# A change to a kernel

A Trainium2 kernel in Tile. Each change is traced through the code before it is run; then its result is given, and at the end why.

## The inputs

From the reference program:

~~~python
D_MODEL = 1024
BATCH = 1
SEQ = 512
DEPTH = 1
PLE_DIM = 256
EPS = 1e-6
N_HEADS_MLA = 8
QK_NOPE_DIM = 64
QK_ROPE_DIM = 32
QK_HEAD_DIM = QK_NOPE_DIM + QK_ROPE_DIM
V_HEAD_DIM = 64
Q_LORA_RANK = 768
KV_LORA_RANK = 256
MLA_WIDTH = N_HEADS_MLA * V_HEAD_DIM
ROPE_BASE = 10000.0
Q_BLOCK = 128
HYENA_WIDTH = 512
FILTER_EMB_DIM = 33
FILTER_ORDER = 64
DECAY_TARGET = 1e-2
FAST_DECAY_PCT = 0.3
SLOW_DECAY_PCT = 1.5
MIX_WIDTH = MLA_WIDTH + HYENA_WIDTH
IN_PROJ_WIDTH = Q_LORA_RANK + KV_LORA_RANK + QK_ROPE_DIM + 3 * HYENA_WIDTH
D_FF = 2816
kernel_name = "hybrid_mla_hyena_convffn_ple_block"
_first_inputs = setup_inputs
_narrow_inputs = setup_inputs
~~~

The reference program's inputs, by name, type and shape:

~~~text
x: float32 [1, 512, 1024]
p: float32 [1, 1, 512, 256]
norm_mix: float32 [1, 1024]
w_in: float32 [1, 1024, 2592]
short_conv_w: float32 [1, 3, 1536]
short_conv_b: float32 [1, 1536]
q_norm: float32 [1, 768]
w_uq: float32 [1, 768, 768]
kv_norm: float32 [1, 256]
w_ukv: float32 [1, 256, 1024]
qk_norm_q: float32 [1, 96]
qk_norm_k: float32 [1, 96]
filt_w1: float32 [1, 33, 64]
filt_b1: float32 [1, 64]
filt_w2: float32 [1, 64, 64]
filt_b2: float32 [1, 64]
filt_w3: float32 [1, 64, 64]
filt_b3: float32 [1, 64]
filt_w_out: float32 [1, 64, 1024]
filt_freq: float32 [1, 64]
hyena_bias: float32 [1, 512]
out_norm_attn: float32 [1, 512]
out_norm_hyena: float32 [1, 512]
w_out: float32 [1, 1024, 1024]
norm_ffn: float32 [1, 1024]
w_up: float32 [1, 1024, 5632]
ffn_conv_w: float32 [1, 3, 5632]
ffn_conv_b: float32 [1, 5632]
w_down: float32 [1, 2816, 1024]
w_ple: float32 [1, 256, 1024]
w_ple_gate: float32 [1, 1024, 1024]
ple_norm: float32 [1, 1024]
~~~

## The kernel

This version passes the check below. Parts that the changes do not touch are left out, as marked.

~~~python
from contextlib import ExitStack
import numpy as np
import concourse.bass as bass
import concourse.tile as tile
from concourse import mybir
from concourse._compat import with_exitstack
F32 = mybir.dt.float32
F32R = mybir.dt.float32r
AF = mybir.ActivationFunctionType
ALU = mybir.AluOpType
AX = mybir.AxisListType
PSUM = bass.MemoryType.PSUM
P = 128
T = 512
EPS = 1e-6
NH = 8
NFF = 22
PARAMS = [
    ("g_mix", 8), ("g_q", 6), ("g_kv", 2), ("cw", 36), ("cb", 12),
    ("gq_n", 1), ("gq_r", 1), ("gk_n", 1), ("gk_r", 1), ("hb", 4),
    ("g_oa", 4), ("g_oh", 4), ("g_ffn", 8), ("fw", 132), ("fb", 44),
    ("g_ple", 8), ("b1", 1), ("b2", 1), ("b3", 1), ("freq", 1),
# ... lines 23 to 32 left out
C3 = float(np.float32(TWO_PI - C1 - C2))
MAGIC = 12582912.0
PI_LO = 3.1415925
@with_exitstack
def tile_encoder_block(
    ctx: ExitStack,
    tc: tile.TileContext,
    xT, pT, params, w_in, w_uq, w_ukn, w_ukv, w_out, w_up, w_down, w_ple, w_gate,
    fw123, fw_out, c_z, c_dec, c_rope, c_id, c_sel, c_selT, c_dft, outT,
):
    nc = tc.nc
    V, S, G, PE, SP = nc.vector, nc.scalar, nc.gpsimd, nc.tensor, nc.sync
    const = ctx.enter_context(tc.tile_pool(name="const", bufs=1))
    apool = ctx.enter_context(tc.tile_pool(name="apool", bufs=16))
    wpool = ctx.enter_context(tc.tile_pool(name="wpool", bufs=2))
    gpool = ctx.enter_context(tc.tile_pool(name="gpool", bufs=20))
    xpool = ctx.enter_context(tc.tile_pool(name="xpool", bufs=8))
    psm = ctx.enter_context(tc.tile_pool(name="psm", bufs=4, space=PSUM))
    psx = ctx.enter_context(tc.tile_pool(name="psx", bufs=4, space=PSUM))
    def mm_ps():
        return psm.tile([P, T], F32, tag="mm", name="mm")
    def ax_ps():
        return psx.tile([P, T], F32, tag="ax", name="ax")
    def atile(dt=F32R):
        return apool.tile([P, T], dt, tag="a", name="a")
    def gtile(dt=F32R):
        return gpool.tile([P, T], dt, tag="g", name="g")
    def f32(ap):
        return ap.bitcast(F32)
    def split(hi, lo, src, g=None):
        if g is None:
            S.activation(hi, src, AF.Copy)
            V.tensor_tensor(lo, src, f32(hi), op=ALU.subtract)
        else:
            S.activation(hi, src, AF.Copy, scale=g)
            V.scalar_tensor_tensor(lo, src, g, f32(hi), op0=ALU.mult, op1=ALU.subtract)
    def wload(src, n=1024):
        raw = wpool.tile([P, 1024], F32, tag="wr", name="wr", bufs=3)
        SP.dma_start(raw[:, :n], src)
        hi = wpool.tile([P, 1024], F32R, tag="wh", name="wh")
        lo = wpool.tile([P, 1024], F32R, tag="wl", name="wl")
        split(hi[:, :n], lo[:, :n], raw[:, :n])
        return hi, lo
    def mms(out, pairs, start=True, stop=True):
        n = len(pairs)
# ... lines 78 to 88 stand in the diff
            for k in range(ks)
        ]
    par = const.tile([P, NPAR], F32, tag="par", name="par")
    SP.dma_start(par, params)
    def pcol(name, i=0, p0=0, p1=P):
        return par[p0:p1, POFF[name] + i : POFF[name] + i + 1]
    ident = const.tile([P, P], F32, tag="ident", name="ident")
    ones = const.tile([P, P], F32, tag="ones", name="ones")
    G.memset(ones, 1.0)
    def newton(out, v, w, p=P):
        S.activation(out, v, AF.Ln)
        S.activation(out, out, AF.Exp, scale=-0.5)
        V.scalar_tensor_tensor(w, v, -0.5, out, op0=ALU.mult, op1=ALU.mult)
        V.tensor_tensor(w, w, out, op=ALU.mult)
        V.scalar_tensor_tensor(out, w, 1.5, out, op0=ALU.add, op1=ALU.mult)
    def rms_bcast(out, ssq, n, tmp):
        ps = ax_ps()
        PE.matmul(ps, ones, ssq, start=True, stop=True)
        v, w = tmp(), tmp()
        V.tensor_scalar(v, ps, 1.0 / n, EPS, op0=ALU.mult, op1=ALU.add)
        newton(out, v, w)
    S.preload_act_table_set("natural_log_exp_and_others")
    p0 = ExitStack()
# ... lines 112 to 117 stand in the diff
    zc = fs.tile([64, T], F32, tag="zc", name="zc")
# ... lines 119 to 157 stand in the diff
        a, n = tmp(), tmp()
        V.tensor_scalar(a, ps, pcol(bcol), pcol("freq"), op0=ALU.add, op1=ALU.mult)
        V.tensor_scalar(n, a, 1.0 / TWO_PI, MAGIC, op0=ALU.mult, op1=ALU.add)
        V.tensor_scalar(n, n, MAGIC, None, op0=ALU.subtract)
        V.scalar_tensor_tensor(a, n, -C1, a, op0=ALU.mult, op1=ALU.add)
        V.scalar_tensor_tensor(a, n, -C2, a, op0=ALU.mult, op1=ALU.add)
        V.scalar_tensor_tensor(a, n, -C3, a, op0=ALU.mult, op1=ALU.add)
        V.tensor_scalar(a, a, PI_LO, -PI_LO, op0=ALU.min, op1=ALU.max)
# ... lines 166 to 296 stand in the diff
        for c in range(4):
            PE.transpose(ps[:, c * P : (c + 1) * P], uu[c][:, b // 2, (b % 2) * P : (b % 2 + 1) * P], ident)
# ... lines 299 to 337 stand in the diff
            uc, us, hc, hs_ = U["c" + q], U["s" + q], H["c" + q, kt], H["s" + q, kt]
            t1, t2 = tmp(), tmp()
            G.tensor_tensor(t1, us, hs_, op=ALU.mult)
            G.tensor_tensor(t2, uc, hs_, op=ALU.mult)
            V.tensor_tensor(uc, uc, hc, op=ALU.mult)
            V.tensor_tensor(uc, uc, t1, op=ALU.subtract)
            V.tensor_tensor(us, us, hc, op=ALU.mult)
            V.tensor_tensor(us, us, t2, op=ALU.add)
            yv += [uc, us]
        yc, ys, yc2, ys2 = yv
        cmb = {}
        for nm, a, b, op in (("ce", yc, yc2, ALU.add), ("se", ys, ys2, ALU.subtract), ("co", yc, yc2, ALU.subtract), ("so", ys, ys2, ALU.add)):
            t = tmp()
            G.tensor_tensor(t, a, b, op=op)
            h, l = atile(), atile()
# ... lines 353 to 367 stand in the diff
    V.scalar_tensor_tensor(v, psq[0:8, :], 1.0 / 768, w, op0=ALU.mult, op1=ALU.mult)
    V.tensor_scalar(v, v, 1.0, EPS, op0=ALU.mult, op1=ALU.add)
    newton(sq8, v, w)
# ... lines 371 to 376 stand in the diff
        mms(ps, prod3(wtiles(w, 6), zq))
        sq = tmp()
        S.activation(sq, ps, AF.Square)
        PE.matmul(ssq_ps[0:8, :], sel[:, m * 8 : (m + 1) * 8], sq, start=m == 0, stop=m == 5)
        q = gtile(F32)
        if m < 4:
            S.activation(q, ps, AF.Copy, scale=pcol("gq_n"))
        else:
            t = tmp()
# ... lines 386 to 403 stand in the diff
    PE.matmul(ssk_ps[0:8, :], sel[:, 48:56], pesq, start=True, stop=False)
    for j in range(4):
        ps = mm_ps()
        mms(ps, prod3(wtiles(wk, 2, j * 256), ck))
        sq = tmp()
        S.activation(sq, ps, AF.Square)
        PE.matmul(ssk_ps[0:8, :], sel[:, j * 8 : (j + 1) * 8], sq, start=False, stop=j == 3)
# ... lines 411 to 432 stand in the diff
        ps = mm_ps()
        l = [tuple(c[x][:, t * P : (t + 1) * P] for x in range(2)) for c in ck]
        r = [tuple(wv[x][:, i * T : (i + 1) * T] for x in range(2)) for i in range(2)]
        mms(ps, prod3(l, r))
        a = gtile().rearrange("p (h d) -> p h d", h=4)
        b = gtile().rearrange("p (h d) -> p h d", h=4)
        for half, tt in ((0, a), (1, b)):
# ... lines 440 to 446 stand in the diff
        for pr, o in (("e", 0), ("o", 256)):
            l, r = [], []
            for kt in range(2):
                for cs in "cs":
                    l.append(tuple(Y[kt][cs + pr][x][:, c * P : (c + 1) * P] for x in range(2)))
                    r.append(tuple(idft[cs + pr, x][:, kt, :] for x in range(2)))
            mms(ps[:, o : o + 256], prod3(l, r))
        t = tmp()
        V.scalar_tensor_tensor(t, uu[c].rearrange("p a b -> p (a b)"), pcol("hb", c), ps, op0=ALU.mult, op1=ALU.add)
        V.tensor_tensor(
            x0[c].rearrange("p (n two) -> p n two", two=2),
            x0[c].rearrange("p (n two) -> p n two", two=2),
            t.rearrange("p (two n) -> p n two", two=2),
# ... lines 460 to 482 stand in the diff
        if m % 2 == 0:
            wcur[half] = wload(w_out[half, m // 2])
        ps = mm_ps()
        mms(ps, prod3(wtiles(wcur[half], 4, (m % 2) * T), rhs))
        t = tmp1()
        V.tensor_tensor(t, ps, R, op=ALU.mult)
        return t
    def hyena_out(m):
        t = out_half(m, 1, yh, Rh)
        xt = xpool.tile([P, T], F32, tag="x", name="x")
# ... lines 493 to 567 stand in the diff
            sq = tmp1()
            S.activation(sq, xm[m], AF.Square)
            G.tensor_tensor(acc6, acc6, sq, op=ALU.add)
        a, b = atile(), atile()
        split(a, b, xm[m], pcol("g_ffn", m))
        xg.append((a, b))
    R2 = const.tile([P, T], F32, tag="R1", name="R2")
    rms_bcast(R2, acc6, 1024, tmp1)
    p1.close()
    fp = ctx.enter_context(tc.tile_pool(name="fp", bufs=1, reuse_waits="tile"))
    def tf():
        return fp.tile([P, T], F32, tag="f", name="f", bufs=8)
    def tt4():
        return fp.tile([P, T], F32, tag="t", name="t", bufs=2)
    hid = []
    for f in range(NFF):
        cc = []
        for s in range(2):
            m = 2 * f + s
            w = wload(w_up[m])
            ps = mm_ps() if s == 0 else ax_ps()
            mms(ps, prod3(wtiles(w, 8), xg))
            z, c = tf(), tf()
            V.tensor_tensor(z, ps, R2, op=ALU.mult)
            conv(c, z, "fw", "fb", m)
            cc.append(c)
        S.activation(cc[0], cc[0], AF.Silu)
        G.tensor_tensor(cc[1], cc[0], cc[1], op=ALU.mult)
        if f < 10:
            a, b = gtile(), gtile()
        else:
            a = fp.tile([P, T], F32R, tag="h", name="h", bufs=24)
            b = fp.tile([P, T], F32R, tag="h", name="h", bufs=24)
        S.activation(a, cc[1], AF.Copy)
        G.tensor_tensor(b, cc[1], f32(a), op=ALU.subtract)
        hid.append((a, b))
    ptr = wpool.tile([P, 1024], F32, tag="wr", name="wr", bufs=3)
    x2 = []
    for m in range(8):
        ps = mm_ps()
        o = 0
        for ci, nk in enumerate((8, 8, 6)):
            w = wload(w_down[m][:, o * P : (o + nk) * P], nk * P)
            mms(ps, prod3(wtiles(w, nk), hid[o : o + nk]), start=ci == 0, stop=ci == 2)
            o += nk
        V.tensor_tensor(xm[m], xm[m], ps, op=ALU.add)
        a, b = atile(), atile()
        split(a, b, xm[m])
        x2.append((a, b))
    SP.dma_start(ptr, pT)
    ph = []
    ph_t, pl_t = fp.tile([P, 1024], F32R, tag="ph", name="ph"), fp.tile([P, 1024], F32R, tag="pl", name="pl")
    split(ph_t, pl_t, ptr)
    ph = [(ph_t[:, i * T : (i + 1) * T], pl_t[:, i * T : (i + 1) * T]) for i in range(2)]
    ev = []
    for m in range(8):
        if m % 4 == 0:
            w = wload(w_ple[m // 4])
        ps = ax_ps()
        mms(ps, prod3(wtiles(w, 2, (m % 4) * 256), ph))
        e = tf()
        S.activation(e, ps, AF.Copy)
        if m == 0:
            acc7 = fp.tile([P, T], F32, tag="acc7", name="acc7")
            S.activation(acc7, ps, AF.Square)
        else:
            sq = tt4()
            S.activation(sq, ps, AF.Square)
            G.tensor_tensor(acc7, acc7, sq, op=ALU.add)
        ev.append(e)
    Re = const.tile([P, T], F32, tag="R1", name="Re")
    rms_bcast(Re, acc7, 1024, tt4)
    for m in range(8):
        V.scalar_tensor_tensor(ev[m], ev[m], pcol("g_ple", m), Re, op0=ALU.mult, op1=ALU.mult)
    for m in range(8):
        w = wload(w_gate[m])
        ps = mm_ps()
        mms(ps, prod3(wtiles(w, 8), x2))
        t = tt4()
        S.activation(t, ps, AF.Sigmoid)
        V.tensor_tensor(t, t, ev[m], op=ALU.mult)
        V.tensor_tensor(t, t, xm[m], op=ALU.add)
        SP.dma_start(outT[m], t)
# ... lines 651 to 655 left out
def _shape_constants():
# ... lines 657 to 662 left out
    z = np.concatenate([t[:, None].astype(np.float64), np.cos(ang), -np.sin(ang)], axis=-1)
    zc = np.zeros((64, T), f)
    zc[0:33] = z[order].T.astype(f)
    lo, hi = np.log(1e-2) / 0.3, np.log(1e-2) / 1.5
    deltas = np.abs(np.linspace(lo, hi, 512, dtype=f))
    dec = np.exp((-t[:, None] * deltas[None, :]).astype(f).astype(np.float64)) / 512.0
    dec = dec[order].reshape(4, P, 512).astype(f)
# ... lines 670 to 672 left out
    rope = np.zeros((P, 2, T), f)
    for g in range(4):
        rope[g * 32 : g * 32 + 16, 0] = c
        rope[g * 32 + 16 : g * 32 + 32, 0] = c
        rope[g * 32 : g * 32 + 16, 1] = -s
        rope[g * 32 + 16 : g * 32 + 32, 1] = s
    sel = np.zeros((P, 56), f)
    selT = np.zeros((40, 6, P), f)
    for j in range(4):
        for i in range(2):
            sel[i * 64 : (i + 1) * 64, j * 8 + 2 * j + i] = 1
            for b in (0, 32):
                selT[b + 2 * j + i, j, i * 64 : (i + 1) * 64] = 1
    for g in range(2):
        for i in range(4):
            sel[i * 32 : (i + 1) * 32, (4 + g) * 8 + 4 * g + i] = 1
            for b in (0, 32):
                selT[b + 4 * g + i, 4 + g, i * 32 : (i + 1) * 32] = 1
# ... lines 691 to 694 left out
    ce, se = np.cos(np.outer(ne, th)), np.sin(np.outer(ne, th))
    co, so = np.cos(np.outer(no, th)), np.sin(np.outer(no, th))
    mats = []
    for m in (ce, se, co, so, ce.T, se.T):
        h = _r11(m)
        l = _r11(m - h)
        for v in (h, l):
            mats.append(v.reshape(2, P, 256).transpose(1, 0, 2))
    dft = np.stack(mats).astype(f)
    ident = np.eye(P, dtype=f)
    return dict(c_z=zc, c_dec=dec, c_rope=rope, c_id=ident, c_sel=sel, c_selT=selT, c_dft=dft)
def _layout(d):
# ... lines 707 to 718 left out
    for c in range(4):
        hy_m.append(c * P + r(P))
# ... lines 721 to 734 left out
    out["xT"] = x.reshape(4, 2, P, T).transpose(0, 2, 1, 3).reshape(4, P, 1024)
    out["pT"] = a["p"][0, 0].T.reshape(2, P, T).transpose(1, 0, 2).reshape(P, 1024)
    out["w_in"] = mk(a["w_in"][0], 8, in_sel)
# ... lines 738 to 741 left out
        [mk(wo[g * 512 : (g + 1) * 512], 4, nat).reshape(4, 2, P, 512).transpose(0, 2, 1, 3).reshape(4, P, 1024) for g in range(2)]
    )
    out["w_up"] = mk(a["w_up"][0], 8, up_sel)
    out["w_down"] = mk(a["w_down"][0], 22, nat)
    out["w_ple"] = mk(a["w_ple"][0], 2, nat).reshape(2, 4, P, 256).transpose(0, 2, 1, 3).reshape(2, P, 1024)
    out["w_gate"] = mk(a["w_ple_gate"][0], 8, nat)
    fw = np.zeros((64, 3, 2, 64), np.float32)
    fw[0:33, 0] = a["filt_w1"][0][:, None, :]
    fw[:, 1] = a["filt_w2"][0][:, None, :]
    fw[:, 2] = a["filt_w3"][0][:, None, :]
    out["fw123"] = fw.reshape(64, 384)
    out["fw_out"] = np.concatenate([a["filt_w_out"][0]] * 2, axis=0)
    def conv_cols(w, sel):
        return np.concatenate([w[:, c].T for c in sel], axis=1)
    cw, cb = a["short_conv_w"][0], a["short_conv_b"][0]
    fcw, fcb = a["ffn_conv_w"][0], a["ffn_conv_b"][0]
    gq, gk = a["qk_norm_q"][0], a["qk_norm_k"][0]
    dup = lambda v: np.tile(v, 2)[:, None]
    pv = {
        "g_mix": cols(a["norm_mix"][0], 8), "g_q": cols(a["q_norm"][0], 6), "g_kv": cols(a["kv_norm"][0], 2),
        "cw": conv_cols(cw, hy_m), "cb": np.stack([cb[c] for c in hy_m], 1),
        "gq_n": np.tile(gq[:64], 2)[:, None], "gq_r": np.tile(gq[64:], 4)[:, None],
        "gk_n": np.tile(gk[:64], 2)[:, None], "gk_r": np.tile(gk[64:], 4)[:, None],
        "hb": cols(a["hyena_bias"][0], 4), "g_oa": cols(a["out_norm_attn"][0], 4),
        "g_oh": cols(a["out_norm_hyena"][0], 4), "g_ffn": cols(a["norm_ffn"][0], 8),
        "fw": conv_cols(fcw, up_sel), "fb": np.stack([fcb[c] for c in up_sel], 1),
        "g_ple": cols(a["ple_norm"][0], 8),
        "b1": dup(a["filt_b1"][0]), "b2": dup(a["filt_b2"][0]), "b3": dup(a["filt_b3"][0]),
        "freq": dup(a["filt_freq"][0]),
    }
    out["params"] = np.concatenate([pv[n] for n, _ in PARAMS], axis=1)
    out.update(_shape_constants())
    return {k: np.ascontiguousarray(v) for k, v in out.items()}
_NAMES = [
    "xT", "pT", "params", "w_in", "w_uq", "w_ukn", "w_ukv", "w_out", "w_up", "w_down", "w_ple", "w_gate",
    "fw123", "fw_out", "c_z", "c_dec", "c_rope", "c_id", "c_sel", "c_selT", "c_dft",
]
def kernel(**inputs):
    import concourse.bacc as _bacc
    from concourse.bass_utils import run_bass_kernel_spmd as _run
    data = _layout(inputs)
    nc = _bacc.Bacc("TRN2", target_bir_lowering=False, num_devices=1)
    arrays, args = {}, []
    for name in _NAMES:
        a = data[name]
# ... lines 787 to 793 stand in the diff
    return np.ascontiguousarray(got.T).reshape(1, T, 1024)
~~~

## The check

Each version is built for the chip and then run in the instruction-level simulator with its race detector on. The run must end, and the outputs must be finite and agree with the reference within bounds. A version can fail by a data race, a semaphore race, a deadlock, NaN or inf, wrong values, a read of memory that it has not written, or a refusal by the build. The simulator fills memory that was never written with NaN and refuses most reads of bytes that still belong to an earlier tile. Tile gives a tile its slot at its first write; tiles of one tag take their slots in the order in which the code first writes them, while other ready work may be reordered; a deadlock over slots is found when the kernel is built.

## Change 1, to the kernel above

~~~diff
--- before.py
+++ after.py
@@ -78,11 +78,7 @@
         for i, (l, r) in enumerate(pairs):
             PE.matmul(out, l, r, start=start and i == 0, stop=stop and i == n - 1)
     def prod3(l, r):
-        return (
-            [(a[0], b[0]) for a, b in zip(l, r)]
-            + [(a[0], b[1]) for a, b in zip(l, r)]
-            + [(a[1], b[0]) for a, b in zip(l, r)]
-        )
+        return [(a[i], b[j]) for a, b in zip(l, r) for i, j in ((0, 0), (0, 1), (1, 0))]
     def wtiles(w, ks, base=0):
         return [
             (w[0][:, base + k * P : base + (k + 1) * P], w[1][:, base + k * P : base + (k + 1) * P])
@@ -112,6 +108,42 @@
     ft = p0.enter_context(tc.tile_pool(name="ft", bufs=1, reuse_waits="tile"))
     def tmp():
         return ft.tile([P, T], F32, tag="t", name="t", bufs=8)
+    def single(name, shape=(P, T), dt=F32):
+        return ft.tile(list(shape), dt, tag=name, name=name)
+    w0 = wload(w_in[0])
+    xraw = []
+    for k in range(8):
+        t = xpool.tile([P, T], F32, tag="x", name="x")
+        SP.dma_start(t, xT[k // 2][:, (k % 2) * T : (k % 2 + 1) * T])
+        xraw.append(t)
+    xs = []
+    for k in range(8):
+        h, l = atile(), atile()
+        split(h, l, xraw[k], pcol("g_mix", k))
+        xs.append((h, l))
+    tmp()
+    accx, accy = single("accx"), single("accy")
+    dft = {(nm, j): single(f"dft{nm}{j}", (P, 2, 256), F32R) for nm in ("ce", "se", "co", "so") for j in range(2)}
+    uu = [single(f"uu{c}", (P, 2, 256)) for c in range(4)]
+    x0 = [single(f"x0{c}") for c in range(4)]
+    ck = [(single(f"ckh{i}", dt=F32R), single(f"ckl{i}", dt=F32R)) for i in range(2)]
+    pesq, kpe = single("pesq"), single("kpe")
+    R1 = const.tile([P, T], F32, tag="R1", name="R1")
+    def in_gemm(m):
+        w = w0 if m == 0 else wload(w_in[m])
+        ps = mm_ps()
+        mms(ps, prod3(wtiles(w, 8), xs))
+        return ps
+    kv_ps = [in_gemm(0)]
+    for k in range(8):
+        if k == 0:
+            S.activation(accx, xraw[k], AF.Square)
+        else:
+            sq = tmp()
+            S.activation(sq, xraw[k], AF.Square)
+            last = G.tensor_tensor(accx, accx, sq, op=ALU.add)
+    rms_bcast(R1, accx, 1024, tmp)
+    kv_ps.append(in_gemm(1))
     p00 = ExitStack()
     fs = p00.enter_context(tc.tile_pool(name="fs", bufs=1))
     fws = fs.tile([64, 384], F32, tag="fws", name="fws")
@@ -119,39 +151,46 @@
     SP.dma_start(zc, c_z)
     SP.dma_start(fws, fw123)
     fwo = fs.tile([P, 1024], F32, tag="fwo", name="fwo")
-    xh, xl = [], []
-    acc = ft.tile([P, T], F32, tag="accx", name="accx")
-    for c in range(4):
-        raw = wpool.tile([P, 1024], F32, tag="wr", name="wr", bufs=3)
-        SP.dma_start(raw, xT[c])
-        for j in range(2):
-            k = 2 * c + j
-            src = raw[:, j * T : (j + 1) * T]
-            h, l = atile(), atile()
-            split(h, l, src, pcol("g_mix", k))
-            xh.append(h)
-            xl.append(l)
-            if k == 0:
-                S.activation(acc, src, AF.Square)
-            else:
-                sq = tmp()
-                S.activation(sq, src, AF.Square)
-                G.tensor_tensor(acc, acc, sq, op=ALU.add)
-    xs = list(zip(xh, xl))
     SP.dma_start(fwo, fw_out)
+    rope = const.tile([P, 2, T], F32, tag="rope", name="rope")
+    SP.dma_start(rope, c_rope)
     SP.dma_start(ident, c_id)
     sel = const.tile([P, 56], F32, tag="sel", name="sel")
     SP.dma_start(sel, c_sel)
-    rope = const.tile([P, 2, T], F32, tag="rope", name="rope")
-    SP.dma_start(rope, c_rope)
     selT = const.tile([40, 6, P], F32R, tag="selT", name="selT")
-    G.dma_start(selT, c_selT)
-    dft = {}
-    for i, nm in enumerate(("ce", "se", "co", "so")):
-        for j in range(2):
-            t = ft.tile([P, 2, 256], F32R, tag=f"dft{nm}{j}", name=f"dft{nm}{j}")
-            G.dma_start(t, c_dft[2 * i + j])
-            dft[nm, j] = t
+    with tc.issue_after(last.ins):
+        for i, nm in enumerate(("ce", "se", "co", "so")):
+            for j in range(2):
+                G.dma_start(dft[nm, j], c_dft[2 * i + j])
+        G.dma_start(selT, c_selT)
+    def latent_kv():
+        c = [tmp(), tmp()]
+        for i in range(2):
+            V.tensor_tensor(c[i], kv_ps[i], R1, op=ALU.mult)
+            if i == 0:
+                S.activation(accy, c[i], AF.Square)
+            else:
+                sq = tmp()
+                S.activation(sq, c[i], AF.Square)
+                G.tensor_tensor(accy, accy, sq, op=ALU.add)
+        rk = tmp()
+        rms_bcast(rk, accy, 256, tmp)
+        for i in range(2):
+            V.tensor_tensor(c[i], c[i], rk, op=ALU.mult)
+            split(ck[i][0], ck[i][1], c[i], pcol("g_kv", i))
+    latent_kv()
+    def rotate(dst, src):
+        sh = tmp()
+        V.stream_shuffle(sh, src, [(j + 16) % 32 for j in range(32)])
+        G.tensor_tensor(dst, src, rope[:, 0, :], op=ALU.mult)
+        V.tensor_tensor(sh, sh, rope[:, 1, :], op=ALU.mult)
+        V.tensor_tensor(dst, dst, sh, op=ALU.add)
+    pe_ps = in_gemm(2)
+    pe = tmp()
+    V.tensor_tensor(pe, pe_ps, R1, op=ALU.mult)
+    S.activation(pesq, pe, AF.Square)
+    S.activation(pe, pe, AF.Copy, scale=pcol("gk_r"))
+    rotate(kpe, pe)
     def sin_layer(hin, kk, col, bcol):
         ps = ax_ps()
         PE.matmul(ps, fws[0:kk, col * P : (col + 1) * P], hin, start=True, stop=True)
@@ -166,131 +205,105 @@
         h = tmp()
         S.activation(h, a, AF.Sin)
         return h
-    R1 = const.tile([P, T], F32, tag="R1", name="R1")
-    h1 = sin_layer(zc[0:33, :], 33, 0, "b1")
-    def in_gemm(m):
-        w = wload(w_in[m])
-        ps = mm_ps()
-        mms(ps, prod3(wtiles(w, 8), xs))
-        return ps
-    kv_ps = [in_gemm(0)]
-    rms_bcast(R1, acc, 1024, tmp)
-    h2 = sin_layer(h1[0:64, :], 64, 1, "b2")
-    kv_ps.append(in_gemm(1))
-    h3 = sin_layer(h2[0:64, :], 64, 2, "b3")
-    ckv = [tmp(), tmp()]
-    acc2 = ft.tile([P, T], F32, tag="acc2", name="acc2")
-    for i in range(2):
-        V.tensor_tensor(ckv[i], kv_ps[i], R1, op=ALU.mult)
-        if i == 0:
-            S.activation(acc2, ckv[i], AF.Square)
-        else:
-            sq = tmp()
-            S.activation(sq, ckv[i], AF.Square)
-            V.tensor_tensor(acc2, acc2, sq, op=ALU.add)
-    rk = tmp()
-    rms_bcast(rk, acc2, 256, tmp)
-    ck = []
-    for i in range(2):
-        V.tensor_tensor(ckv[i], ckv[i], rk, op=ALU.mult)
-        h = ft.tile([P, T], F32R, tag=f"ckh{i}", name=f"ckh{i}")
-        l = ft.tile([P, T], F32R, tag=f"ckl{i}", name=f"ckl{i}")
-        split(h, l, ckv[i], pcol("g_kv", i))
-        ck.append((h, l))
-    def rotate(dst, src):
-        sh = tmp()
-        V.stream_shuffle(sh, src, [(j + 16) % 32 for j in range(32)])
-        G.tensor_tensor(dst, src, rope[:, 0, :], op=ALU.mult)
-        V.tensor_tensor(sh, sh, rope[:, 1, :], op=ALU.mult)
-        V.tensor_tensor(dst, dst, sh, op=ALU.add)
-    pe_ps = in_gemm(2)
-    pe = tmp()
-    V.tensor_tensor(pe, pe_ps, R1, op=ALU.mult)
-    pesq = ft.tile([P, T], F32, tag="pesq", name="pesq")
-    S.activation(pesq, pe, AF.Square)
-    S.activation(pe, pe, AF.Copy, scale=pcol("gk_r"))
-    kpe = ft.tile([P, T], F32, tag="kpe", name="kpe")
-    rotate(kpe, pe)
-    hs = gtile()
-    S.activation(hs, h3, AF.Copy)
-    V.tensor_tensor(hs[64:128, :], h3[64:128, :], f32(hs[64:128, :]), op=ALU.subtract)
-    fe, fo = tmp(), tmp()
-    V.tensor_tensor(fe, fwo[:, 0:T], fwo[:, T:1024], op=ALU.add)
-    V.tensor_tensor(fo, fwo[:, 0:T], fwo[:, T:1024], op=ALU.subtract)
-    fw_hl = []
-    for nm, src in (("e", fe), ("o", fo)):
-        h, l = gtile(), gtile()
-        split(h, l, src)
-        fw_hl.append((h, l))
-    def filt(i, jt):
-        ps = mm_ps()
-        l = hs[:, jt * P : (jt + 1) * P]
-        mms(ps, [(l, fw_hl[i][0]), (l, fw_hl[i][1])])
-        return ps
     H = {}
-    orow = fs.tile([1, T], F32, tag="orow", name="orow")
-    ps = filt(1, 0)
-    V.tensor_scalar(orow, ps[0:1, :], 0.5, 0.0, op0=ALU.mult, op1=ALU.add)
-    for i, cs in ((0, "c"), (1, "s")):
-        eo = []
-        for jt in range(4):
-            ps = filt(i, jt)
-            d = fs.tile([P, T], F32, tag="dec", name="dec", bufs=2)
-            SP.dma_start(d, c_dec[jt])
+    def fold(a, b, pse, pso, cs):
+        o = tmp()
+        S.activation(o, pso, AF.Copy)
+        V.tensor_tensor(a, pse, o, op=ALU.add)
+        if cs == "c":
+            V.tensor_tensor(b, pse, o, op=ALU.subtract)
+        else:
+            V.tensor_tensor(b, o, pse, op=ALU.subtract)
+    def forward(kt, cs, src):
+        pse, pso = mm_ps(), mm_ps()
+        for ps, pr, js in ((pse, "e", (0, 1)), (pso, "o", (2, 3))):
+            m = [
+                tuple(dft[cs + pr, x][:, n, kt * P : (kt + 1) * P] for x in range(2))
+                for n in range(2)
+            ]
+            mms(ps, prod3(m, [src[j] for j in js]))
+        return pse, pso
+    def filter_steps():
+        h = sin_layer(zc[0:33, :], 33, 0, "b1")
+        yield
+        h = sin_layer(h[0:64, :], 64, 1, "b2")
+        yield
+        h = sin_layer(h[0:64, :], 64, 2, "b3")
+        yield
+        hs = gtile()
+        S.activation(hs, h, AF.Copy)
+        V.tensor_tensor(hs[64:128, :], h[64:128, :], f32(hs[64:128, :]), op=ALU.subtract)
+        fw_hl = []
+        for op in (ALU.add, ALU.subtract):
             t = tmp()
-            if i == 0 and jt == 0:
-                V.tensor_copy(t, ps)
-                V.scalar_tensor_tensor(t[0:1, :], t[0:1, :], 0.5, orow, op0=ALU.mult, op1=ALU.add)
-                V.tensor_tensor(t, t, d, op=ALU.mult)
-            else:
-                V.tensor_tensor(t, ps, d, op=ALU.mult)
+            G.tensor_tensor(t, fwo[:, 0:T], fwo[:, T:1024], op=op)
             h, l = gtile(), gtile()
             split(h, l, t)
-            eo.append((h, l))
-        for kt in range(2):
-            pse, pso = mm_ps(), mm_ps()
-            for ps, pr, js in ((pse, "e", (0, 1)), (pso, "o", (2, 3))):
-                m = [
-                    tuple(dft[cs + pr, x][:, n, kt * P : (kt + 1) * P] for x in range(2))
-                    for n in range(2)
-                ]
-                mms(ps, prod3(m, [eo[j] for j in js]))
-            o = tmp()
-            S.activation(o, pso, AF.Copy)
-            hk = xpool.tile([P, T], F32, tag="x", name="x")
-            hk2 = xpool.tile([P, T], F32, tag="x", name="x")
-            V.tensor_tensor(hk, pse, o, op=ALU.add)
-            if cs == "c":
-                V.tensor_tensor(hk2, pse, o, op=ALU.subtract)
-            else:
-                V.tensor_tensor(hk2, o, pse, op=ALU.subtract)
-            H[cs, kt] = hk
-            H[cs + "2", kt] = hk2
-    p00.close()
-    p01 = ExitStack()
-    fu = p01.enter_context(tc.tile_pool(name="fu", bufs=1, reuse_waits="tile"))
+            fw_hl.append((h, l))
+        yield
+        def filt(i, jt):
+            ps = mm_ps()
+            l = hs[:, jt * P : (jt + 1) * P]
+            mms(ps, [(l, fw_hl[i][0]), (l, fw_hl[i][1])])
+            return ps
+        orow = fs.tile([1, T], F32, tag="orow", name="orow")
+        ps = filt(1, 0)
+        V.tensor_scalar(orow, ps[0:1, :], 0.5, 0.0, op0=ALU.mult, op1=ALU.add)
+        for i, cs in ((0, "c"), (1, "s")):
+            eo = []
+            for jt in range(4):
+                ps = filt(i, jt)
+                d = fs.tile([P, T], F32, tag="dec", name="dec", bufs=2)
+                SP.dma_start(d, c_dec[jt])
+                t = tmp()
+                if i == 0 and jt == 0:
+                    V.tensor_copy(t, ps)
+                    V.scalar_tensor_tensor(t[0:1, :], t[0:1, :], 0.5, orow, op0=ALU.mult, op1=ALU.add)
+                    V.tensor_tensor(t, t, d, op=ALU.mult)
+                else:
+                    V.tensor_tensor(t, ps, d, op=ALU.mult)
+                h, l = gtile(), gtile()
+                split(h, l, t)
+                eo.append((h, l))
+                if jt == 1:
+                    yield
+            yield
+            for kt in range(2):
+                pse, pso = forward(kt, cs, eo)
+                hk = xpool.tile([P, T], F32, tag="x", name="x")
+                hk2 = xpool.tile([P, T], F32, tag="x", name="x")
+                fold(hk, hk2, pse, pso, cs)
+                H[cs, kt] = hk
+                H[cs + "2", kt] = hk2
+                if kt == 0:
+                    yield
     def conv(c, z, w, b, m):
         S.activation(c, z, AF.Identity, scale=pcol(w, 3 * m + 1), bias=pcol(b, m))
         V.scalar_tensor_tensor(c[:, 1:T], z[:, 0 : T - 1], pcol(w, 3 * m), c[:, 1:T], op0=ALU.mult, op1=ALU.add)
         V.scalar_tensor_tensor(c[:, 0 : T - 1], z[:, 1:T], pcol(w, 3 * m + 2), c[:, 0 : T - 1], op0=ALU.mult, op1=ALU.add)
-    uu, x0 = [], []
+    steps = filter_steps()
     x1c = None
     for m in range(12):
         ps = in_gemm(3 + m)
         z = tmp()
         V.tensor_tensor(z, ps, R1, op=ALU.mult)
-        if m < 8:
-            c = tmp()
-        else:
-            c = ft.tile([P, T], F32, tag=f"x0{m}", name=f"x0{m}")
-            x0.append(c)
+        c = tmp() if m < 8 else x0[m - 8]
         conv(c, z, "cw", "cb", m)
         if m < 8 and m % 2 == 0:
             x1c = c
         elif m < 8:
-            u = ft.tile([P, 2, 256], F32, tag=f"uu{m}", name=f"uu{m}")
-            V.tensor_tensor(u.rearrange("p two n -> p n two"), x1c.rearrange("p (n two) -> p n two", two=2), c.rearrange("p (n two) -> p n two", two=2), op=ALU.mult)
-            uu.append(u)
+            G.tensor_tensor(
+                uu[m // 2].rearrange("p two n -> p n two"),
+                x1c.rearrange("p (n two) -> p n two", two=2),
+                c.rearrange("p (n two) -> p n two", two=2),
+                op=ALU.mult,
+            )
+        next(steps, None)
+    for _ in steps:
+        pass
+    p00.close()
+    p01 = ExitStack()
+    fu = p01.enter_context(tc.tile_pool(name="fu", bufs=1, reuse_waits="tile"))
     uT = []
     for b in range(4):
         ps = ax_ps()
@@ -299,39 +312,14 @@
         h, l = gtile(), gtile()
         split(h, l, ps)
         uT.append((h, l))
-    zq = []
-    acc3 = ft.tile([P, T], F32, tag="accx", name="acc3")
-    for m in range(6):
-        ps = in_gemm(15 + m)
-        h, l = gtile(), gtile()
-        split(h, l, ps, pcol("g_q", m))
-        zq.append((h, l))
-        if m == 0:
-            S.activation(acc3, ps, AF.Square)
-        else:
-            sq = tmp()
-            S.activation(sq, ps, AF.Square)
-            G.tensor_tensor(acc3, acc3, sq, op=ALU.add)
     Y = []
-    for kt in range(2):
+    def transform_u(kt):
         U = {}
         for cs in "cs":
-            pse, pso = mm_ps(), mm_ps()
-            for ps, pr, js in ((pse, "e", (0, 1)), (pso, "o", (2, 3))):
-                m = [
-                    tuple(dft[cs + pr, x][:, n, kt * P : (kt + 1) * P] for x in range(2))
-                    for n in range(2)
-                ]
-                mms(ps, prod3(m, [uT[j] for j in js]))
-            o = tmp()
-            S.activation(o, pso, AF.Copy)
+            pse, pso = forward(kt, cs, uT)
             a = fu.tile([P, T], F32, tag="u", name="u", bufs=4)
             b = fu.tile([P, T], F32, tag="u", name="u", bufs=4)
-            V.tensor_tensor(a, pse, o, op=ALU.add)
-            if cs == "c":
-                V.tensor_tensor(b, pse, o, op=ALU.subtract)
-            else:
-                V.tensor_tensor(b, o, pse, op=ALU.subtract)
+            fold(a, b, pse, pso, cs)
             U[cs], U[cs + "2"] = a, b
         yv = []
         for q in ("", "2"):
@@ -353,15 +341,21 @@
             split(h, l, t)
             cmb[nm] = (h, l)
         Y.append(cmb)
-    idft = {}
-    for i, nm in enumerate(("ce", "se")):
-        for j in range(2):
-            t = ft.tile([P, 2, 256], F32R, tag=f"dft{nm}{j}", name=f"idft{nm}{j}")
-            G.dma_start(t, c_dft[8 + 2 * i + j])
-            idft[nm, j] = t
-            idft[("co", "so")[i], j] = dft[("co", "so")[i], j]
+    zq = []
+    for m in range(6):
+        ps = in_gemm(15 + m)
+        h, l = gtile(), gtile()
+        split(h, l, ps, pcol("g_q", m))
+        zq.append((h, l))
+        if m == 0:
+            S.activation(accx, ps, AF.Square)
+        else:
+            sq = tmp()
+            S.activation(sq, ps, AF.Square)
+            G.tensor_tensor(accx, accx, sq, op=ALU.add)
+    transform_u(0)
     psq = ax_ps()
-    PE.matmul(psq[0:8, :], ones[:, 0:8], acc3, start=True, stop=True)
+    PE.matmul(psq[0:8, :], ones[:, 0:8], accx, start=True, stop=True)
     sq8 = fu.tile([8, T], F32, tag="sq8", name="sq8")
     v, w = tmp()[0:8, :], tmp()[0:8, :]
     V.tensor_tensor(w, R1[0:8, :], R1[0:8, :], op=ALU.mult)
@@ -371,6 +365,7 @@
     V.tensor_tensor(sq8, sq8, R1[0:8, :], op=ALU.mult)
     qt = []
     ssq_ps = ax_ps()
+    idft = {}
     for m in range(6):
         w = wload(w_uq[m], 768)
         ps = mm_ps()
@@ -386,18 +381,14 @@
             S.activation(t, ps, AF.Copy, scale=pcol("gq_r"))
             rotate(q, t)
         qt.append(q)
-    v8 = fu.tile([8, T], F32, tag="v8", name="v8")
-    v, w = tmp()[0:8, :], tmp()[0:8, :]
-    V.tensor_tensor(v, sq8, sq8, op=ALU.mult)
-    V.scalar_tensor_tensor(v, ssq_ps[0:8, :], 1.0 / 96, v, op0=ALU.mult, op1=ALU.mult)
-    V.tensor_scalar(v, v, 1.0, EPS, op0=ALU.mult, op1=ALU.add)
-    newton(v8, v, w)
-    V.scalar_tensor_tensor(v8, v8, 96.0 ** -0.5, sq8, op0=ALU.mult, op1=ALU.mult)
-    sT = const.tile([P, 4, 8], F32, tag="sT", name="sT")
-    pst = ax_ps()
-    for i in range(4):
-        PE.transpose(pst[:, i * 8 : (i + 1) * 8], v8[:, i * P : (i + 1) * P], ident[0:8, 0:8])
-    V.tensor_copy(sT.rearrange("p a b -> p (a b)"), pst[:, 0:32])
+        if m == 2:
+            transform_u(1)
+            for i, nm in enumerate(("ce", "se")):
+                for j in range(2):
+                    t = ft.tile([P, 2, 256], F32R, tag=f"dft{nm}{j}", name=f"idft{nm}{j}")
+                    G.dma_start(t, c_dft[8 + 2 * i + j])
+                    idft[nm, j] = t
+                    idft[("co", "so")[i], j] = dft[("co", "so")[i], j]
     wk = wload(w_ukn)
     kt_ = []
     ssk_ps = ax_ps()
@@ -411,22 +402,13 @@
         k = gtile(F32)
         S.activation(k, ps, AF.Copy, scale=pcol("gk_n"))
         kt_.append(k)
-    t8 = fu.tile([40, T], F32R, tag="t8", name="t8")
-    G.memset(f32(t8), 0.0)
-    v, w, r = tmp()[0:8, :], tmp()[0:8, :], tmp()[0:8, :]
-    V.tensor_scalar(v, ssk_ps[0:8, :], 1.0 / 96, EPS, op0=ALU.mult, op1=ALU.add)
-    newton(r, v, w)
-    S.activation(t8[0:8, :], r, AF.Copy)
-    V.tensor_tensor(t8[32:40, :], r, f32(t8[0:8, :]), op=ALU.subtract)
-    for j in range(6):
-        ps = ax_ps()
-        PE.matmul(ps, selT[:, j, :], t8, start=True, stop=True)
-        if j < 4:
-            V.tensor_tensor(kt_[j], kt_[j], ps, op=ALU.mult)
-        else:
-            k = gtile(F32)
-            V.tensor_tensor(k, kpe, ps, op=ALU.mult)
-            kt_.append(k)
+    v8 = fu.tile([8, T], F32, tag="v8", name="v8")
+    v, w = tmp()[0:8, :], tmp()[0:8, :]
+    V.tensor_tensor(v, sq8, sq8, op=ALU.mult)
+    V.scalar_tensor_tensor(v, ssq_ps[0:8, :], 1.0 / 96, v, op0=ALU.mult, op1=ALU.mult)
+    V.tensor_scalar(v, v, 1.0, EPS, op0=ALU.mult, op1=ALU.add)
+    newton(v8, v, w)
+    V.scalar_tensor_tensor(v8, v8, 96.0 ** -0.5, sq8, op0=ALU.mult, op1=ALU.mult)
     wv = wload(w_ukv)
     vt = []
     for t in range(4):
@@ -440,7 +422,27 @@
             src = ps[:, half * 256 : (half + 1) * 256].rearrange("p (h d) -> p h d", h=4)
             split(tt[:, :, 0:64], tt[:, :, 64:128], src)
         vt.append((a, b))
-    acc4 = ft.tile([P, T], F32, tag="acc2", name="acc4")
+    t8 = fu.tile([40, T], F32R, tag="t8", name="t8")
+    G.memset(f32(t8), 0.0)
+    v, w, r = tmp()[0:8, :], tmp()[0:8, :], tmp()[0:8, :]
+    V.tensor_scalar(v, ssk_ps[0:8, :], 1.0 / 96, EPS, op0=ALU.mult, op1=ALU.add)
+    newton(r, v, w)
+    S.activation(t8[0:8, :], r, AF.Copy)
+    V.tensor_tensor(t8[32:40, :], r, f32(t8[0:8, :]), op=ALU.subtract)
+    sT = const.tile([P, 4, 8], F32, tag="sT", name="sT")
+    pst = ax_ps()
+    for i in range(4):
+        PE.transpose(pst[:, i * 8 : (i + 1) * 8], v8[:, i * P : (i + 1) * P], ident[0:8, 0:8])
+    V.tensor_copy(sT.rearrange("p a b -> p (a b)"), pst[:, 0:32])
+    for j in (0, 4, 1, 2, 3, 5):
+        ps = ax_ps()
+        PE.matmul(ps, selT[:, j, :], t8, start=True, stop=True)
+        if j < 4:
+            V.tensor_tensor(kt_[j], kt_[j], ps, op=ALU.mult)
+        else:
+            k = gtile(F32)
+            V.tensor_tensor(k, kpe, ps, op=ALU.mult)
+            kt_.append(k)
     yh = []
     for c in range(4):
         ps = mm_ps()
@@ -460,23 +462,31 @@
             op=ALU.mult,
         )
         if c == 0:
-            S.activation(acc4, x0[c], AF.Square)
+            S.activation(accy, x0[c], AF.Square)
         else:
             sq = tmp()
             S.activation(sq, x0[c], AF.Square)
-            G.tensor_tensor(acc4, acc4, sq, op=ALU.add)
+            G.tensor_tensor(accy, accy, sq, op=ALU.add)
     for c in range(4):
         h, l = atile(), atile()
         split(h, l, x0[c], pcol("g_oh", c))
         yh.append((h, l))
     Rh = const.tile([P, T], F32, tag="R1", name="Rh")
-    rms_bcast(Rh, acc4, 512, tmp)
+    rms_bcast(Rh, accy, 512, tmp)
     p01.close()
     p0.close()
     p1 = ExitStack()
     at = p1.enter_context(tc.tile_pool(name="at", bufs=1, reuse_waits="tile"))
     def tmp1():
         return at.tile([P, T], F32, tag="t", name="t", bufs=4)
+    pts = [at.tile([P, 4, 256], F32R, tag=g, name=g, bufs=3) for g in ("pth", "ptl")]
+    prs = at.tile([P, T], F32, tag="pr", name="pr", bufs=4)
+    yps = at.tile([P, T], F32, tag="yp", name="yp", bufs=2)
+    tmp1()
+    acc5 = at.tile([P, T], F32, tag="acc5", name="acc5")
+    acc6 = at.tile([P, T], F32, tag="acc6", name="acc6")
+    Ra = at.tile([P, T], F32, tag="Ra", name="Ra")
+    ap_ = p1.enter_context(tc.tile_pool(name="ap", bufs=2, reuse_waits="tile"))
     xm = []
     wcur = {}
     def out_half(m, half, rhs, R):
@@ -493,75 +503,104 @@
         SP.dma_start(xt, xT[m // 2][:, (m % 2) * T : (m % 2 + 1) * T])
         G.tensor_tensor(xt, xt, t, op=ALU.add)
         xm.append(xt)
-    acc5 = at.tile([P, T], F32, tag="acc5", name="acc5")
-    ya = []
-    yp = None
-    for h in range(NH):
-        j, i = h // 2, h % 2
-        g4, i4 = h // 4, h % 4
-        hl = {}
+    hl, prob, pt_hl, po = {}, {}, {}, {}
+    def prep(h):
+        j, i, g4, i4 = h // 2, h % 2, h // 4, h % 4
         for nm, src in (("q", qt), ("k", kt_)):
-            raw = at.tile([96, T], F32, tag=f"{nm}r", name=f"{nm}r", bufs=2)
+            raw = ap_.tile([96, T], F32, tag=f"{nm}r", name=f"{nm}r")
             SP.dma_start(raw[0:64, :], src[j][i * 64 : (i + 1) * 64, :])
             SP.dma_start(raw[64:96, :], src[4 + g4][i4 * 32 : (i4 + 1) * 32, :])
-            a = at.tile([96, T], F32R, tag=f"{nm}h", name=f"{nm}h", bufs=2)
-            b = at.tile([96, T], F32R, tag=f"{nm}l", name=f"{nm}l", bufs=2)
-            split(a, b, raw)
-            hl[nm] = (a, b)
-        po = psx.tile([P, T], F32, tag="ax", name="po")
-        for half in range(2):
-            pth = at.tile([P, 4, 256], F32R, tag="pth", name="pth", bufs=3)
-            ptl = at.tile([P, 4, 256], F32R, tag="ptl", name="ptl", bufs=3)
-            for u in range(2):
-                t = half * 2 + u
-                ps = ax_ps()
-                l = [tuple(z[:, t * P : (t + 1) * P] for z in hl["q"])]
-                mms(ps, prod3(l, [hl["k"]]))
-                st = at.tile([P, 4], F32, tag="st", name="st", bufs=4)
-                sc = sT[:, t, h : h + 1]
-                V.reduce_max(st[:, 0:1], ps, axis=AX.X)
-                V.tensor_scalar(st[:, 1:2], st[:, 0:1], sc, -1.0, op0=ALU.mult, op1=ALU.mult)
-                pr = at.tile([P, T], F32, tag="pr", name="pr", bufs=3)
-                S.activation(pr, ps, AF.Exp, scale=sc, bias=st[:, 1:2], accum_out=st[:, 2:3])
-                V.reciprocal(st[:, 3:4], st[:, 2:3])
-                G.tensor_scalar(pr, pr, st[:, 3:4], 0.0, op0=ALU.mult, op1=ALU.add)
-                pt = ax_ps()
-                for kt in range(4):
-                    PE.transpose(pt[:, kt * P : (kt + 1) * P], pr[:, kt * P : (kt + 1) * P], ident)
-                split(
-                    pth[:, :, u * P : (u + 1) * P],
-                    ptl[:, :, u * P : (u + 1) * P],
-                    pt.rearrange("p (a b) -> p a b", a=4),
-                )
-            l = [vt[kt][h // 4][:, h % 4, :] for kt in range(4)]
-            mms(
-                po[:, half * 256 : (half + 1) * 256],
-                [(l[kt], pth[:, kt, :]) for kt in range(4)] + [(l[kt], ptl[:, kt, :]) for kt in range(4)],
-            )
+            a = ap_.tile([96, T], F32R, tag=f"{nm}h", name=f"{nm}h")
+            b = ap_.tile([96, T], F32R, tag=f"{nm}l", name=f"{nm}l")
+            S.activation(a, raw, AF.Copy)
+            G.tensor_tensor(b, raw, f32(a), op=ALU.subtract)
+            hl[h, nm] = (a, b)
+    def scores(n):
+        h, t = divmod(n, 4)
+        ps = ax_ps()
+        mms(ps, prod3([tuple(z[:, t * P : (t + 1) * P] for z in hl[h, "q"])], [hl[h, "k"]]))
+        st = at.tile([P, 4], F32, tag="st", name="st", bufs=4)
+        sc = sT[:, t, h : h + 1]
+        V.reduce_max(st[:, 0:1], ps, axis=AX.X)
+        V.tensor_scalar(st[:, 1:2], st[:, 0:1], sc, -1.0, op0=ALU.mult, op1=ALU.mult)
+        pr = at.tile([P, T], F32, tag="pr", name="pr", bufs=4)
+        S.activation(pr, ps, AF.Exp, scale=sc, bias=st[:, 1:2], accum_out=st[:, 2:3])
+        V.reciprocal(st[:, 3:4], st[:, 2:3])
+        G.tensor_scalar(pr, pr, st[:, 3:4], 0.0, op0=ALU.mult, op1=ALU.add)
+        prob[n] = pr
+    def turn(n):
+        h, t = divmod(n, 4)
+        half, u = divmod(t, 2)
+        if u == 0:
+            pt_hl[h, half] = [at.tile([P, 4, 256], F32R, tag=g, name=g, bufs=3) for g in ("pth", "ptl")]
+        pth, ptl = pt_hl[h, half]
+        pt = ax_ps()
+        pr = prob.pop(n)
+        for kt in range(4):
+            PE.transpose(pt[:, kt * P : (kt + 1) * P], pr[:, kt * P : (kt + 1) * P], ident)
+        split(
+            pth[:, :, u * P : (u + 1) * P],
+            ptl[:, :, u * P : (u + 1) * P],
+            pt.rearrange("p (a b) -> p a b", a=4),
+        )
+    def weigh(h, half):
+        if half == 0:
+            po[h] = mm_ps()
+        pth, ptl = pt_hl.pop((h, half))
+        l = [vt[kt][h // 4][:, h % 4, :] for kt in range(4)]
+        mms(
+            po[h][:, half * 256 : (half + 1) * 256],
+            [(l[kt], pth[:, kt, :]) for kt in range(4)] + [(l[kt], ptl[:, kt, :]) for kt in range(4)],
+        )
+    ya = []
+    def finish(h):
+        nonlocal yps
+        j, i = divmod(h, 2)
+        o = po.pop(h)
         if i == 0:
-            yp = at.tile([P, T], F32, tag="yp", name="yp", bufs=2)
+            yps = at.tile([P, T], F32, tag="yp", name="yp", bufs=2)
         t = tmp1()
-        S.activation(t[0:64, :], po[64:128, :], AF.Copy)
-        V.tensor_tensor(yp[i * 64 : (i + 1) * 64, :], po[0:64, :], t[0:64, :], op=ALU.add)
+        S.activation(t[0:64, :], o[64:128, :], AF.Copy)
+        V.tensor_tensor(yps[i * 64 : (i + 1) * 64, :], o[0:64, :], t[0:64, :], op=ALU.add)
         if i == 1:
             if j == 0:
-                S.activation(acc5, yp, AF.Square)
+                S.activation(acc5, yps, AF.Square)
             else:
                 sq = tmp1()
-                S.activation(sq, yp, AF.Square)
+                S.activation(sq, yps, AF.Square)
                 G.tensor_tensor(acc5, acc5, sq, op=ALU.add)
             a, b = atile(), atile()
-            split(a, b, yp, pcol("g_oa", j))
+            split(a, b, yps, pcol("g_oa", j))
             ya.append((a, b))
-        hyena_out(h)
-    Ra = at.tile([P, T], F32, tag="Ra", name="Ra")
+    LAG = 2
+    NU = 4 * NH
+    prep(0)
+    prep(1)
+    fill = 0
+    for n in range(NU + LAG + 2):
+        if n < NU:
+            if n % 4 == 0 and 1 < n // 4 + 1 < NH:
+                prep(n // 4 + 1)
+            scores(n)
+        d = n - LAG
+        if 0 <= d < NU:
+            turn(d)
+        d -= 1
+        if 0 <= d < NU and d % 2 == 1:
+            weigh(d // 4, (d % 4) // 2)
+            if d % 4 == 3:
+                finish(d // 4)
+        if n % 5 == 2 and fill < 8:
+            hyena_out(fill)
+            fill += 1
+    while fill < 8:
+        hyena_out(fill)
+        fill += 1
     rms_bcast(Ra, acc5, 512, tmp1)
-    acc6 = at.tile([P, T], F32, tag="acc6", name="acc6")
     xg = []
     for m in range(8):
         t = out_half(m, 0, ya, Ra)
-        G.tensor_tensor(xm[m], xm[m], t, op=ALU.add)
-    for m in range(8):
+        V.tensor_tensor(xm[m], xm[m], t, op=ALU.add)
         if m == 0:
             S.activation(acc6, xm[m], AF.Square)
         else:
@@ -787,7 +826,7 @@
         arrays[f"in_{name}_dram"] = a
         args.append(nc.dram_tensor(f"in_{name}_dram", a.shape, mybir.dt.from_np(a.dtype), kind="ExternalInput").ap())
     args.append(nc.dram_tensor("out_0_dram", (8, P, T), F32, kind="ExternalOutput").ap())
-    with tile.TileContext(nc) as tc:
+    with tile.TileContext(nc, schedule_with_timeline_sim=False) as tc:
         tile_encoder_block(tc, *args)
     r = _run(nc, [arrays], core_ids=[0])
     got = np.asarray(r.results[0]["out_0_dram"]).reshape(1024, T)
~~~

### Trace

1. Hunks in order.
   - `prod3`: pair order per k.
   - Pool `ft`: all tags but "t" declared early through `single`, x kept in `xpool` ("x", 8), `in_gemm` moved up.
   - `fs` loads reordered. The Pool DMAs for `dft` and `selT` go under `issue_after`.
   - `latent_kv`, `rotate` and `kpe` moved up.
   - The filter becomes a generator stepped between the 12 short-conv GEMMs ("mm", "t", "g", "x").
   - `transform_u(kt)` becomes a function: `transform_u(0)` after the `zq` loop, `transform_u(1)` and the `idft` loads inside the `w_uq` loop at `m == 2`.
   - `v8`, `t8` and `sT` moved; `kt_` products in order 0,4,1,2,3,5.
   - `accx`/`accy` reused; pool `at` declared early, new pool `ap`.
   - Attention becomes a lagged pipeline; `po` moves from "ax" to "mm".
   - `xm` add moved to V; `schedule_with_timeline_sim=False`.

2. `prod3`. For 8 k-tiles the list still has 24 pairs: (hi,hi), (hi,lo), (lo,hi) for each k. `start` falls on the first and `stop` on the last, so the bits of the bank are cleared once and the rest accumulate. Only the rounding order differs.

3. Early part. `xraw` takes all 8 "x" slots, and each is read by one `split` and one Square. `accx` is written at k=0 and added to by G for k=1..7; `rms_bcast` reads it after that. `R1` is written before `latent_kv`, `pe` and the z products read it. `kv_ps` holds two of four "mm" slots, and `latent_kv` reads both before `in_gemm(2)` needs its own. The placeholder `tmp()` is never written, so it gets no slot by the stated rule. Closed.

4. Constants. Each `dft[nm, j]` is a declared tile written by `G.dma_start` from `c_dft[2 * i + j]`, indices 0..7. The source is F32 and the tile F32R, a cast, which the Trainium skill's DMA page ties to the GpSimd queue, and G issues it. `last` is the k=7 add on G, traced earlier, so the edge points backward and makes no cycle.

5. Generator: how many steps, and does "t" (8) hold? Yields: 3 for the sine layers, 1 after `fw_hl`, then 3 for each `cs`, so 10. The loop calls `next` 12 times, and the drain after it finds nothing left. Worst "t" set, counted as if all were live at once: `x1c`, the old `h`, `z`, `c`, `a`, `n`, the new `h`, 7 in all. For "g": `hs` 1, `fw_hl` 4, `eo` 8 make 13. The second eight come after the cosine `eo` pairs have had their last read in `forward(1, "c", eo)`. The eight `hk`/`hk2` tiles need the `xraw` slots, whose readers are all earlier. This ends well.

6. `uu` products on G: all operands are in SBUF (`uu`, `x1c`, `c`), so the ban on GpSimd in PSUM is not touched. The `fold` reads PSUM on V with one PSUM operand and `o` in SBUF. Legal.

7. "g" slots after the filter. `gpool` has `bufs=20` and every `gtile` carries tag "g". Writes in code order:
   - `uT`: b = 0..3, `h, l = gtile(), gtile()`, 8 tiles.
   - `zq`: m = 0..5, two each, 12 tiles.
   
   Total 20. The pool is full when the `zq` loop ends. `transform_u(0)` takes "a", "u" and "t" tiles and no "g".

8. Question: which slot does `q` of m=0 get in the `w_uq` loop? Its write is `S.activation(q, ps, AF.Copy, scale=pcol("gq_n"))` into `q = gtile(F32)`, the 21st tile.
   - A `zq` slot comes free only after the m=5 matmuls, since `prod3(wtiles(w, 6), zq)` reads all six pairs at every m.
   - A `uT` slot comes free only after `transform_u(1)`, since `forward(kt, cs, uT)` reads all four pairs, for "c" and for "s". That call stands after `qt.append(q)` at m == 2.
   
   The former code ran both kt values before this loop, so `uT` was dead there.

9. Could the scheduler run `transform_u(1)` ahead while `q` waits? It needs "mm" slots, of which there are 4, first written in code order: `ps` of m=0, of m=1, of m=2, then `pse`, `pso`. Each `ps` is freed only when `q` has read it.
   - ps0 held, waiting for q0, which waits for a "g" slot.
   - ps1 held, waiting for q1; ps2 held, waiting for q2, same reason.
   - `pse` takes the fourth slot. `pso` needs a fifth.
   
   `fold` reads `pso` first (`S.activation(o, pso, AF.Copy)`), so `pse` is not freed either. Even the "c" half of `transform_u(1)` cannot end, and `uT` is not released.

10. Is there another exit? The last `zq` reader is m=5, whose `ps` comes behind `pso` in "mm" order. No other "g" tile is live: `hs`, `fw_hl` and `eo` are already dead and were not counted in the 20. `kt_`, `vt` and the other later tiles come after. The cycle is: q0 needs a "g" slot, the slot needs `transform_u(1)`, that needs an "mm" slot, and the "mm" slot needs q0. It closes on every order the rules permit.

11. Remaining places. `kt_` appends indices 4 then 5, in the right order. Later "g" use is 6+4+8+2 = 20. "ax" holds `ssq_ps` and `ssk_ps` through `v8`, with two left. `po` on "mm" is held from `weigh(h,0)` to `finish(h)` beside `hyena_out`'s one tile. The second `weigh` start clears bits and not data, as the Trainium skill's PSUM page states, so the finished first half stays. `pr` grows by one 2 KiB slot, a small growth. `idft` replaces `dft` ce/se after `transform_u(1)`; its readers are tracked.

12. Weighing. No earlier space, shape or operand fault was found. The "g" exhaustion, coupled with the four "mm" slots, is certain on every schedule, and it is met when the kernel is built. The forecast is a deadlock over slots at the first `q` tile.

Verdict before the run: it deadlocks (chance of passing: 4 in 100).

### Result

The version deadlocked.

~~~text
DeadlockException: Deadlock detected!
Tile idftse0_1550 (needed by I-1551, InstDMACopy from kernel.py::389) is waiting for a slot of tag 'dftse0' of pool 'ft' (bufs=1); all of that tag's slots are held by dftse0_144.
Tile idftse1_1552 (needed by I-1553, InstDMACopy from kernel.py::389) is waiting for a slot of tag 'dftse1' of pool 'ft' (bufs=1); all of that tag's slots are held by dftse1_145.
Tile x_2727 (needed by I-2728, InstDMACopy from kernel.py::503) is waiting for a slot of tag 'x' (without tag= or offset=, a tile's tag is its name) of pool 'xpool' (bufs=8); all of that tag's slots are held by x_2078, x_2225, x_2407, x_2554, x_781, x_782, x_973, x_974.
Tile g_1404 (needed by I-1405, InstActivation from kernel.py::378) is waiting for a slot of tag 'g' (without tag= or offset=, a tile's tag is its name) of pool 'gpool' (bufs=20); all of that tag's slots are held by g_1024, g_1025, g_1033, g_1034, g_1042, g_1043, g_1051, g_1052, g_1086, g_1087, g_1122, g_1123, g_1160, g_1161, g_1198, g_1199, g_1236, g_1237, g_1274, g_1275.
Tile wh_1622 (needed by I-1624, InstActivation from kernel.py::64) is waiting for a slot of tag 'wh' (without tag= or offset=, a tile's tag is its name) of pool 'wpool' (bufs=2); all of that tag's slots are held by wh_1556, wh_1586.
Tile mm_1467 (needed by I-1474, InstMatmult from kernel.py::79) is waiting for a slot of tag 'mm' (without tag= or offset=, a tile's tag is its name) of pool 'psm' (bufs=4); all of that tag's slots are held by mm_1382, mm_1412, mm_1442, mm_1466.
Tile wr_2057 (needed by I-2058, InstDMACopy from kernel.py::71) is waiting for a slot of tag 'wr' (without tag= or offset=, a tile's tag is its name) of pool 'wpool' (bufs=3); all of that tag's slots are held by wr_1620, wr_1656, wr_1724.
If the tiles on a line above must be live at the same time, raise bufs= for their tag or give some of them another tag.
  line 829, in kernel: with tile.TileContext(nc, schedule_with_timeline_sim=False) as tc:
~~~

## Trying a fix

Steps 8 to 10 found this: g_1404 is q0, its 20 slots are uT (g_1024 to g_1052) and zq (g_1086 to g_1275), and mm_1467 is pso. The repair must trace transform_u(1) before q0; one w_uq product can still precede it.

~~~diff
--- before.py
+++ after.py
@@ -374,4 +374,6 @@
         S.activation(sq, ps, AF.Square)
         PE.matmul(ssq_ps[0:8, :], sel[:, m * 8 : (m + 1) * 8], sq, start=m == 0, stop=m == 5)
+        if m == 0:
+            transform_u(1)
         q = gtile(F32)
         if m < 4:
@@ -383,5 +385,4 @@
         qt.append(q)
         if m == 2:
-            transform_u(1)
             for i, nm in enumerate(("ce", "se")):
                 for j in range(2):
~~~

Only the m=0 product then holds an "mm" slot during transform_u(1); three remain for pse and pso. Its end frees eight uT slots, enough for six q tiles, and lets idft replace dft. Tag "a" carries eight tiles per Y entry, 16 in all, once xs is dead. The risk is a later fault: in the merged xg loop, m=4 waits for ya, but the remaining out_half calls need no new "a" tile, so that should close. Chance of passing: 83 in 100.

The patched version passed the check.

The pass confirms that `transform_u(1)` before the first `q` write breaks the cycle; the patched version was not run on a chip. The patch cures the fault. It gives up the place of `transform_u(1)` behind the m=1 and m=2 products, keeping it behind m=0. "must trace transform_u(1) before q0" is too strong: by count, one more "g" slot would let q0 free an "mm" slot for `pso`, if SBUF has room.

## Why change 1 failed

The rule is Tile's slot order as the check states it: a tile waits for a free slot of its tag, and tiles of one tag are first written in code order. Work behind a blocked "g" write may go ahead only as far as the slots that it needs itself reach, here those of "mm" for the matmuls of `transform_u(1)`. Before the change both `kt` trips stood ahead of the `w_uq` loop, so all readers of `uT` were traced before any `q` write and waited on none.

On a chip. The build stops while the instructions are being ordered, so no program exists and nothing reaches a chip.

The trace in hindsight. The forecast before the run was right. Steps 7 to 10 decided it, and their counts hold: 8 + 12 fills tag "g", and three `ps` with `pse` fill "mm".

The absence of 'dftce0' from the waits agrees with step 9: the `pse` matmuls of "c" could run ahead, but the transform as a whole could not.

The build's own reordering found no way out either; that no allowed order has one rests on the count in steps 8 to 10. The attention pipeline, the `po` move, the merged `xg` loop and the early tile declarations were first run in the patched version, where they passed together with the rest; none was tested alone.

To carry over. When the last reader of a tile group is moved into a loop that writes new tiles of the same tag, count that tag's live slots at each new write traced ahead of that reader. Where such a write must wait for the reader, check whether the reader can get every slot it needs, here those of "mm" in PSUM, before that write is done.
